# A change to a kernel

A Trainium2 kernel in raw Bass. Each change is traced through the code before it is run; then its result is given, and at the end why.

## The inputs

From the reference program:

~~~python
D_MODEL = 1024
BATCH = 1
SEQ = 1024
DEPTH = 1
DEC_BATCH = 1
DEC_SEQ = 32
PAST_LEN = 512
CHUNK = 64
N_META = 16
Q_BLOCK = 128
META_PAD = Q_BLOCK - N_META
RET_HEADS = 4
RET_QK_DIM = D_MODEL // 8
RET_V_DIM = D_MODEL // 4
RET_QK_W = RET_HEADS * RET_QK_DIM
RET_V_W = RET_HEADS * RET_V_DIM
FOX_HEADS = 8
FOX_DIM = D_MODEL // 8
FOX_W = FOX_HEADS * FOX_DIM
D_FF = 4 * D_MODEL
ROPE_BASE = 10000.0
EPS = 1e-6
NEG_INF = -1e30
IN_SIZES = (RET_QK_W, RET_QK_W, RET_V_W, RET_V_W, FOX_W, FOX_W, FOX_W, FOX_HEADS, D_MODEL, D_MODEL)
IN_W = 2 * RET_QK_W + 2 * RET_V_W + 3 * FOX_W + FOX_HEADS + 2 * D_MODEL
kernel_name = "hybrid_retention_fox_stream_step"
_drawn_inputs = setup_inputs
def setup_inputs(seed: int = 0) -> dict:
    key = jax.random.key(seed)
    ks = jax.random.split(key, 20)
    nrm = jax.random.normal
    x_prompt = nrm(ks[0], (BATCH, SEQ, D_MODEL), jnp.float32)
    x_sample = nrm(ks[1], (DEC_BATCH, DEC_SEQ, D_MODEL), jnp.float32)
    state_ret = 0.3 * nrm(ks[2], (DEPTH, DEC_BATCH, RET_HEADS, RET_QK_DIM, RET_V_DIM), jnp.float32)
    cache_fox_k = nrm(ks[3], (DEPTH, DEC_BATCH, PAST_LEN, FOX_HEADS, FOX_DIM), jnp.float32)
    cache_fox_v = nrm(ks[4], (DEPTH, DEC_BATCH, PAST_LEN, FOX_HEADS, FOX_DIM), jnp.float32)
    b_forget = jnp.linspace(1.0, 5.0, FOX_HEADS, dtype=jnp.float32)[None, :] + 0.1 * nrm(ks[5], (DEPTH, FOX_HEADS), jnp.float32)
    cache_fox_logf = jax.nn.log_sigmoid(
        b_forget[:, None, None, :] + 0.5 * nrm(ks[6], (DEPTH, DEC_BATCH, PAST_LEN, FOX_HEADS), jnp.float32))
    meta_tokens = nrm(ks[7], (N_META, D_MODEL), jnp.float32)
    norm1_g = 1.0 + 0.02 * nrm(ks[8], (DEPTH, D_MODEL), jnp.float32)
    w_in = nrm(ks[9], (DEPTH, D_MODEL, IN_W), jnp.float32) * D_MODEL ** -0.5
    q_norm_g = 1.0 + 0.02 * nrm(ks[10], (DEPTH, FOX_DIM), jnp.float32)
    k_norm_g = 1.0 + 0.02 * nrm(ks[11], (DEPTH, FOX_DIM), jnp.float32)
    ret_gn_g = 1.0 + 0.02 * nrm(ks[12], (DEPTH, RET_V_W), jnp.float32)
    w_ret_out = nrm(ks[13], (DEPTH, RET_V_W, D_MODEL), jnp.float32) * RET_V_W ** -0.5
    w_fox_out = nrm(ks[14], (DEPTH, FOX_W, D_MODEL), jnp.float32) * FOX_W ** -0.5
    w_o = nrm(ks[15], (DEPTH, D_MODEL, D_MODEL), jnp.float32) * D_MODEL ** -0.5
    norm2_g = 1.0 + 0.02 * nrm(ks[16], (DEPTH, D_MODEL), jnp.float32)
    w_ff1 = nrm(ks[17], (DEPTH, D_MODEL, D_FF), jnp.float32) * D_MODEL ** -0.5
    w_ff2 = nrm(ks[18], (DEPTH, D_FF, D_MODEL), jnp.float32) * D_FF ** -0.5
    return {"x_prompt": x_prompt, "x_sample": x_sample, "state_ret": state_ret,
            "cache_fox_k": cache_fox_k, "cache_fox_v": cache_fox_v, "cache_fox_logf": cache_fox_logf,
            "meta_tokens": meta_tokens, "norm1_g": norm1_g, "w_in": w_in, "b_forget": b_forget,
            "q_norm_g": q_norm_g, "k_norm_g": k_norm_g, "ret_gn_g": ret_gn_g,
            "w_ret_out": w_ret_out, "w_fox_out": w_fox_out, "w_o": w_o, "norm2_g": norm2_g,
            "w_ff1": w_ff1, "w_ff2": w_ff2}
def setup_inputs(seed=0):
    import zlib
    import numpy as np
    out = dict(_drawn_inputs(seed))
    spreads = {}
    factors = {'q_norm_g': 186.898, 'ret_gn_g': 22.17, 'norm2_g': 9.279}
    for name, (base, spread) in spreads.items():
        noise = np.random.default_rng([zlib.crc32(name.encode()), seed]).standard_normal(out[name].shape)
        drawn = base * np.exp(spread * noise) if base else spread * noise
        out[name] = __import__('jax').numpy.asarray(drawn.astype(out[name].dtype))
    for name, factor in factors.items():
        out[name] = (out[name] * factor).astype(out[name].dtype)
    return out
~~~

## The kernel

This version passes the check below. Parts that the changes do not touch are left out, as marked.

~~~python
from contextlib import ExitStack
import concourse.bass as bass
from concourse import mybir
F32 = mybir.dt.float32
F32R = mybir.dt.float32r
ALU = mybir.AluOpType
ACT = mybir.ActivationFunctionType
AX = mybir.AxisListType
P = 128
D = 1024
KC = D // P
SEQ = 1024
NT = SEQ // P
NS = 32
NM = 16
NPAST = 512
NC = NPAST // P
TOUT = SEQ + NS
TALL = TOUT + NM
TPAD = (NT + 1) * P
NQ = NT + 1
FH = 8
RH = 4
RV = 256
# ... lines 25 to 28 left out
UNIT = 1024
NB = 2
MB = 6
def hybrid_step(nc, x_prompt, x_sample, state_ret, cache_k, cache_v, cache_logf, meta, norm1_g, w_in,
# ... lines 33 to 36 left out
    def sb(name, shape, dt=F32, stack=ctx):
        return stack.enter_context(nc.sbuf_tensor(name, shape, dt))
    def sem(name):
        return ctx.enter_context(nc.semaphore(name))
# ... lines 41 to 46 left out
    ck = cache_k.rearrange("l b t h d -> (l b t) (h d)")
    cv = cache_v.rearrange("l b t h d -> (l b t) (h d)")
# ... lines 49 to 59 left out
    pk = p_k.rearrange("l b t h d -> (l b t) (h d)")
    pv = p_v.rearrange("l b t h d -> (l b t) (h d)")
    plf = p_logf.rearrange("l b t h -> (l b t) h")
    sk = s_k.rearrange("l b t h d -> (l b t) (h d)")
    sv = s_v.rearrange("l b t h d -> (l b t) (h d)")
# ... lines 65 to 67 left out
    pq = dram("q_rows", (NM + SEQ, D))
    sq = dram("q_rows_sample", (NS, D))
    prv = dram("rv_rows", (NM + SEQ, D))
    srv = dram("rv_rows_sample", (NS, D))
    rot = dram("rotated", (8, P, TALL))
    gates = dram("gates", (3 * KC, P, TOUT))
    negc = dram("neg_cumsum", (FH, SEQ + NM + NPAST + NS))
    foxT = dram("fox_out_T", (KC, P, TOUT))
    retT = dram("ret_out_T", (KC, P, TOUT))
    hrow = dram("h_rows", (TOUT, D))
    xh = sb("act_hi", [P, KC, TPAD], F32R)
    xl = sb("act_lo", [P, KC, TPAD], F32R)
    raw = sb("w_raw", [P, 2, UNIT])
# ... lines 81 to 89 stand in the diff
    lsum = sb("row_sum", [P, 2])
    linv = sb("row_sum_inv", [P, 2])
    bfT = sb("b_forget_col", [FH, 1])
    def arena(sizes):
        with ExitStack() as s:
            return [sb(n, shape, dt, s) for n, shape, dt in sizes]
    xt, xn, g1, xsq = arena([("x_rows", [P, NQ, D], F32), ("xn_rows", [P, 2, D], F32), ("norm1_bc", [P, D], F32), ("x_squares", [P, 2, D], F32)])
    lfc, cosT, sinT, gq, gk, cst, crow, lfr, ncum, _, junk, lf, _, rows = arena([
        ("lf_tmp", [FH, 2, TALL], F32), ("cos", [P, TALL], F32), ("sin", [P, TALL], F32),
        ("gq_bc", [P, P], F32), ("gk_bc", [P, P], F32), ("cumsum", [FH, TALL + NPAST], F32),
# ... lines 100 to 115 stand in the diff
        ("rv_rows_sb", [P, NT, RV], F32), ("rv_rows_m", [NM, RV], F32), ("rv_rows_s", [NS, RV], F32),
        ("y_raw", [P, NQ, RV], F32), ("bn_stats", [P, NQ, 8], F32), ("ret_gate_T", [P, 2, TOUT], F32),
        ("attention_end", [P, 312], F32), ("sample_state", [P, RV], F32), ("rqT", [P, TALL], F32),
        ("rkT", [P, TALL], F32), ("decay", [P, 264], F32)])
    _, _, _, araw0, _, mtmp, _, araw1 = arena([
        ("stage_kept2", [P, 2, TALL], F32), ("merged_T_kept", [P, KC, TOUT], F32), ("ret_state_kept", [P, RV], F32),
        ("ret_out_back0", [P, 3, TOUT], F32), ("x_again_kept", [P, 3008], F32), ("gated", [P, 2, 352], F32),
        ("kept", [P, 1504], F32), ("ret_out_back1", [P, 3, TOUT], F32)])
    hsb, hn, xrow, g2, hsq = arena([("h_sb", [P, NQ, D], F32), ("hn_rows", [P, 2, D], F32),
                               ("x_again", [P, 2, NQ, 256], F32), ("norm2_bc", [P, D], F32), ("h_squares", [P, 2, D], F32)])
    yT, hback, yout, uh, ul, relu, usq = arena([
        ("y_T", [P, KC, TOUT], F32), ("h_back", [P, 2, D], F32), ("y_rows", [P, 2, D], F32),
        ("u_hi", [P, 4, TOUT], F32R), ("u_lo", [P, 4, TOUT], F32R), ("relu", [P, 2, 352], F32), ("u", [P, 2, 352], F32)])
    pt = ctx.enter_context(nc.psum_tensor("ps_turn", [P, 2, 512], F32))
    with ExitStack() as narrow:
        pd = narrow.enter_context(nc.psum_tensor("ps_dense", [P, NB, 512], F32))
        ps = narrow.enter_context(nc.psum_tensor("ps_scores", [P, 3 * 512], F32))
        po = narrow.enter_context(nc.psum_tensor("ps_out", [P, 512], F32))
    pm = ctx.enter_context(nc.psum_tensor("ps_mlp", [P, MB, 512], F32))
    w_in_s = [sem(f"w_landed{i}") for i in range(2)]
    w_hi_s = sem("w_hi_ready")
    w_lo_s = sem("w_lo_ready")
# ... lines 138 to 144 stand in the diff
    a_ssq = sem("ssq_ready")
    a_root = sem("root_ready")
    v_norm = sem("rows_normed")
    t_done = [sem("turned0"), sem("turned1")]
# ... lines 149 to 153 left out
    class At:
        def __init__(self, first, step=0, i=None):
            self.first, self.step, self.i = first, step, i
        def __add__(self, k):
            return At(self.first + k, self.step, self.i)
        def __sub__(self, k):
            return self + (-k)
        def mod(self, m):
            assert self.i is None or self.step % m == 0
            return self.first % m
        def times(self, m, plus=0):
            return At(self.first * m + plus, self.step * m, self.i).v
        @property
        def v(self):
            return self.first if self.i is None else self.i * self.step + self.first
# ... lines 169 to 172 left out
    U_GB, N_GB = U_TURN + 3 * FH, N_TURN + 9 * FH
# ... lines 174 to 183 left out
    ST_GB = ST_TURN + 64 * FH
# ... lines 185 to 187 left out
    def bank(n):
# ... lines 189 to 191 left out
    def load_unit(sp, u, src):
        wait(sp, w_lo_s, (u - 1).v)
        k = src.shape[1]
        sp.dma_start(raw[:, u.mod(2), :].rearrange("p (k m) -> p k m", k=k), src).then_inc(w_in_s[u.mod(2)], 16)
    def split_hi(act, u, n):
        act.wait_ge(w_in_s[u.mod(2)], At(u.first // 2, u.step // 2, u.i).times(16, 16))
# ... lines 198 to 203 left out
    def turned_piece(pe, n, us, c, w, part, hi=xh, lo=xl, kc=KC, m0=0, parts=3):
        if part == 0:
            wait(pe, bank_free, (n - ((MB if in_mlp(n) else NB) - 1)).v)
        width = UNIT // kc
        a, b = (x[:, us, :].rearrange("p (k m) -> p k m", m=width) for x in (wh, wl))
        each = 3 * kc // parts
        for x in range(part * each, (part + 1) * each):
            k = x // 3
            lhs, rhs = ((b, hi), (a, lo), (a, hi))[x % 3]
            mm = nc.tensor.matmul(bank(n)[:, 0:w], lhs[:, k, m0:m0 + P], rhs[:, k, c:c + w],
                                  start=(x == 0), stop=(x == 3 * kc - 1))
        if part == parts - 1:
            mm.then_inc(mm_done, 1)
    def turned_step(pe, n, us, c, w, **kw):
        turned_piece(pe, n, us, c, w, 0, parts=1, **kw)
    def strip_step(pe, n, u, i):
        wait(pe, bank_free, (n - 1).v)
        for k in range(KC):
# ... lines 222 to 224 left out
            for q, (lhs, rhs) in enumerate(((xh, b), (xl, a), (xh, a))):
                mm = nc.tensor.matmul(pd[:, n.mod(NB), 0:256], lhs[:, k, t], rhs,
                                      start=(k == 0 and q == 0), stop=(k == KC - 1 and q == 2))
        mm.then_inc(mm_done, 1)
    def link(dve, ins, chain):
        ins.then_inc(dch, 1)
        chain[0] = chain[0] + 1
        dve.wait_ge(dch, chain[0].v)
    def root_end(dve, w, scale, chain, c0=0):
# ... lines 234 to 236 left out
        link(dve, nc.vector.tensor_tensor(t, e, v, ALU.mult), chain)
        link(dve, nc.vector.tensor_scalar(e, t, -0.5, 1.5, ALU.mult, ALU.add), chain)
        link(dve, nc.vector.scalar_tensor_tensor(o, rr, scale, e, ALU.mult, ALU.mult), chain)
    def turn_rows_pe(pe, rows_ap, i, a_base, norm_base):
        pe.wait_ge(v_norm, norm_base + i + 1)
        for g in range(2):
            wait(pe, a_lo, a_base + max(2 * i + g - 1, 0))
            for c in range(4):
                mm = nc.tensor.transpose(pt[:, g, c * P:c * P + P],
                                         rows_ap[:, i % 2, (4 * g + c) * P:(4 * g + c + 1) * P], ident[:])
            mm.then_inc(t_done[g], 1)
    def resplit_hi(j, src):
        c, w = O3[j]
        for k in range(KC):
            nc.scalar.copy(xh[:, k, c:c + w], src[k][:, c:c + w]).then_inc(a_hi, 1)
    def resplit_lo(dve, j, src, base):
        c, w = O3[j]
        for k in range(KC):
            dve.wait_ge(a_hi, base + KC * j + k + 1)
            nc.vector.tensor_tensor(xl[:, k, c:c + w], src[k][:, c:c + w], xh[:, k, c:c + w], ALU.subtract).then_inc(a_lo, 1)
# ... lines 257 to 267 left out
    def turn_rows_act(act, i, t_base):
        for g in range(2):
            act.wait_ge(t_done[g], t_base[g] + i + 1)
            nc.scalar.copy(act_cols(xh, i, g), pt[:, g, :].rearrange("p (c t) -> p c t", c=4)).then_inc(a_hi, 1)
    def turn_rows_dve(dve, i, h_base):
        for g in range(2):
            dve.wait_ge(a_hi, h_base + 2 * i + g + 1)
            nc.vector.tensor_tensor(act_cols(xl, i, g), pt[:, g, :].rearrange("p (c t) -> p c t", c=4),
                                    act_cols(xh, i, g), ALU.subtract).then_inc(a_lo, 1)
    def att_groups():
        out = []
# ... lines 279 to 285 stand in the diff
        return out
    GROUPS = att_groups()
    PER_BANK = [sum(g[2] == b for g in GROUPS) for b in range(2)]
    T_ATT = [NQ + 1, NQ + 1]
    T_NORM2 = [T_ATT[b] + FH * PER_BANK[b] for b in range(2)]
# ... lines 291 to 295 left out
    NKEY = SEQ + NM
    def turn_prologue(q):
        if q < 2:
            return [(qrow[:, 4 * q + x, :], x * P, P) for x in range(4)], [(qT[:, 512 * q:512 * q + 512], 0, 512)]
        if q < 4:
            z = q - 2
# ... lines 302 to 336 stand in the diff
    D_GQ, D_COL = P, 2 * P
    C_KP, C_KM, C_KS, C_GP, C_GS = range(5)
    RT_GROUPS = [(e, [(e, 4 * z + x, P) for x in range(4)]) for e in range(2) for z in range(2)]
    RT_GROUPS.append((None, [(0, NT, P), (1, NT, P)]))
# ... lines 341 to 346 left out
    stored = sem("stored")
    unit_v = sem("rotated_ready")
    lf_raw = sem("logf_raw")
    lf_e = sem("logf_exp")
# ... lines 351 to 356 stand in the diff
    m_done = sem("max_done")
    e_done = sem("exp_done")
    p_done = sem("probs_ready")
# ... lines 360 to 389 left out
    def _(sp):
        sp.dma_start(ident[:], c_ident).then_inc(const_in, 16)
# ... lines 392 to 396 left out
        sp.dma_start(maskf[:], c_mask).then_inc(const_in, 16)
# ... lines 398 to 405 left out
        sp.dma_start(xt[NS:NS + NM, NT, :], meta).then_inc(x_in[NT], 16)
# ... lines 407 to 412 left out
        strip_units(At(U_STRIP + 2), slice(W_FQ + 256, W_FQ + 512))
        sp.wait_ge(a_lo, A_NORM1)
        for dst, src in ((crow[:], clf.rearrange("(c p) h -> p c h", p=P)), (gq[:], q_norm_g[0].partition_broadcast(P)),
                         (gk[:], k_norm_g[0].partition_broadcast(P)), (cosT[:], c_cos), (sinT[:], c_sin)):
            sp.dma_start(dst, src).then_inc(small_in, 16)
        for s in range(2, 4):
            strip_units(At(U_STRIP + 2 * s), slice(W_FQ + 256 * s, W_FQ + 256 * s + 256))
        for kind in range(1, 4):
            with sp.Fori(0, 2) as i:
                for s in range(2):
# ... lines 423 to 436 stand in the diff
        def turn_unit(h, q):
            load_unit(sp, At(U_TURN + 3 * h.first + q, 3 * h.step, h.i),
# ... lines 439 to 444 stand in the diff
        sp.wait_ge(stored, 12 * ST_STRIP)
        load_v(At(0))
        turn_unit(At(0), 2)
        def next_head(h):
            turn_unit(h + 1, 0)
            turn_unit(h + 1, 1)
            sp.wait_ge(s_done, h.times(9, 1))
# ... lines 452 to 455 left out
        with sp.Fori(0, FH // 2 - 1) as i:
            for b in range(2):
                next_head(At(b, 2, i))
        next_head(At(FH - 2))
# ... lines 460 to 463 left out
        def load_gate(x, kind):
            sp.wait_ge(bank_free, N_FOX + 3 * (x - 1))
            sp.dma_start(stage[:, x % 2, 0:TOUT], gates[3 * (x % 8) + kind]).then_inc(g_in[x % 2], 16)
        def load_ret_qk(r):
            for dst, src in ((rqT[:], rot[r]), (rkT[:], rot[RH + r]), (dec[:], c_decay[r])):
                sp.dma_start(dst, src).then_inc(ld_r, 16)
        def load_ret_v(r):
            c = slice(r * RV, r * RV + RV)
            for dst, src in ((rvrow[:], prv[NM:, c].rearrange("(i p) d -> p i d", p=P)), (rvm[:], prv[0:NM, c]),
                             (rvs[:], srv[:, c])):
                sp.dma_start(dst, src).then_inc(ld_rv, 16)
        def load_ret_gate(r):
            for dst, src in ((s0s[:], st_in[r]), (rgT[:, 0, :], gates[6 * r]), (rgT[:, 1, :], gates[6 * r + 3])):
                sp.dma_start(dst, src).then_inc(ld_s, 16)
# ... lines 478 to 483 left out
        sp.wait_ge(s_done, 9 * (FH - 1) + 1)
# ... lines 485 to 569 left out
    def _(pool):
        nc.gpsimd.memset(xt[:, NT, :], 0.0).then_inc(pad_ok, 1)
        def store_strip(s, prompt, sample, c, normed, n=None):
# ... lines 573 to 576 left out
            src = rows[:, s.mod(2)]
            pool.dma_start(prompt[NM:, c].rearrange("(i p) d -> p i d", p=P), src[:, 0:NT, :]).then_inc(stored, 16)
            pool.wait_ge(stored, s.times(ST_STRIP, 16))
            pool.dma_start(sample[:, c], src[0:NS, NT, :]).then_inc(stored, 16)
            pool.dma_start(prompt[0:NM, c], src[NS:NS + NM, NT, :]).then_inc(stored, 16)
            pool.wait_ge(stored, s.times(ST_STRIP, ST_STRIP))
        def store_logf():
            pool.wait_ge(s_read, 1)
            pool.dma_start(negc, ncum[:]).then_inc(lf_st, 16)
            pool.wait_ge(lf_r, 1)
            pool.dma_start(plf[NM:, :].rearrange("(i p) h -> p i h", p=P), lfr[:, 0:NT, :]).then_inc(lf_st, 16)
            pool.dma_start(slf, lfr[0:NS, NT, :]).then_inc(lf_st, 16)
            pool.dma_start(plf[0:NM, :], lfr[NS:NS + NM, NT, :]).then_inc(lf_st, 16)
# ... lines 590 to 601 left out
        with pool.Fori(0, FH // 2) as i:
            for b in range(2):
                h = At(b, 2, i)
                pool.wait_ge(unit_v, h.times(1, 1))
                pool.dma_start(row_of(rot, h), stage[:, b, :]).then_inc(stored, 16)
                pool.wait_ge(stored, h.times(64, ST_TURN + 16))
                pool.wait_ge(bank_free, h.times(9, N_TURN + 6))
                pool.dma_start(row_of(gates, h, 3, 0), stage[:, 1 - b, 0:TOUT]).then_inc(stored, 16)
                pool.wait_ge(stored, h.times(64, ST_TURN + 32))
                pool.wait_ge(o_read, h.times(9, O0 + 9))
                pool.dma_start(row_of(foxT, h), fst[:]).then_inc(stored, 16)
                pool.wait_ge(stored, h.times(64, ST_TURN + 48))
                pool.wait_ge(bank_free, h.times(9, N_TURN + 9))
                pool.dma_start(row_of(gates, h, 3, 1), stage[:, b, 0:TOUT]).then_inc(stored, 16)
# ... lines 616 to 618 left out
        def ret_head(r, gb):
            def store_gb(q):
                pool.wait_ge(bank_free, r.times(12, N_GB + 3 * q + 3))
                pool.dma_start(row_of(gates, r, 12, 3 * q + 2), stage[:, q % 2, 0:TOUT]).then_inc(stored, 16)
# ... lines 623 to 643 left out
        for s in range(4):
            c = slice(256 * s, 256 * s + 256)
            pool.wait_ge(bank_free, N_WO + NQ * (s + 1))
            pool.dma_start(hrow[0:SEQ, c].rearrange("(i p) d -> p i d", p=P), hsb[:, 0:NT, c]).then_inc(h_st, 16)
            pool.dma_start(hrow[SEQ:, c], hsb[0:NS, NT, c]).then_inc(h_st, 16)
# ... lines 649 to 652 left out
    def _(pe):
# ... lines 654 to 663 left out
        for j, (c, w) in enumerate(T3):
# ... lines 665 to 669 left out
        def logf_turns():
            pe.wait_ge(small_in, 80)
            for c in range(NC):
                mm = nc.tensor.transpose(pt[0:FH, 0, c * P:c * P + P], crow[:, c, :], ident[:])
            mm.then_inc(t_done[0], 1)
            pe.wait_ge(lf_ok, 1)
            for i in range(NQ):
                w = P if i < NT else NS + NM
                mm = nc.tensor.transpose(pt[0:w, 1, FH * i:FH * i + FH], lf[:, i * P:i * P + w], ident[0:FH, 0:FH])
            mm.then_inc(t_done[1], 1)
        for s in range(1, 4):
            strip(At(U_STRIP + 2 * s), At(N_STRIP + NQ * s))
            if s == 1:
                logf_turns()
        for kind in range(1, 4):
# ... lines 685 to 691 stand in the diff
            if j < 0:
                for src, c, n in turn_prologue(blocks)[0]:
# ... lines 694 to 702 stand in the diff
                pe.wait_ge(t_read[b], h.times(PER_BANK[b], T_READ0[b] + sum(x[2] == b for x in GROUPS[:g])))
        def scores(h, j):
            pe.wait_ge(s_read, h.times(9, S0 + j))
            if j == 0:
                turned_before(h, 6)
            if j < NT:
# ... lines 709 to 723 stand in the diff
            for g in step_groups(j)[:2]:
                tgroup(h, g)
        def weigh(h, j):
            gs = step_groups(j)
            for g in gs[2:]:
                tgroup(h, g)
            early = [b for g in gs[:2] for b in GROUPS[g][1]]
            turned_before(h, gs[:2][-1] + 1)
            if j == 0:
                pe.wait_ge(ld_v, h.times(64, 64))
# ... lines 734 to 746 stand in the diff
            c, w = (T3 if x == 0 else O3)[j]
            u = At(U_TURN + 3 * h.first + x, 3 * h.step, h.i)
            if p % 9 == 0:
                pe.wait_ge(w_lo_s, (u + 1).v)
            turned_piece(pe, At(N_TURN + 9 * h.first + p // 3, 9 * h.step, h.i), ring(u), c, w, p % 3)
        for head in range(FH):
# ... lines 753 to 770 left out
        def ret_a(r, c):
            c0, m = CH[c]
            if c:
                pe.wait_ge(r_ad, r.times(NCH, c))
                nc.tensor.matmul(ps[0:m, 0:m], rkT[:, c0:c0 + m], rqT[:, c0:c0 + m], start=True, stop=True)
            nc.tensor.transpose(pt[0:m, 0, 0:P], rkT[:, c0:c0 + m], ident[:]).then_inc(r_a, 1)
        def ret_b(r, c):
            c0, m = CH[c]
# ... lines 779 to 782 left out
            mm = nc.tensor.matmul(ps[:, 1024:1024 + RV], kd[0:m, c % 2, :], v, start=True, stop=True)
            if c == 0:
                mm.then_inc(r_b, 1)
            else:
                st = s0s if c == NCH - 1 else state
                nc.tensor.matmul(ps[0:m, 512:512 + RV], sTd[0:m, c % 2, 0:m], v, start=True, stop=False)
                nc.tensor.matmul(ps[0:m, 512:512 + RV], qg[:, c % 2, 0:m], st[:], start=False, stop=True).then_inc(r_b, 1)
# ... lines 790 to 796 left out
        def ret_head(r, fox):
# ... lines 798 to 812 left out
            for q, (e, tiles) in enumerate(RT_GROUPS):
                if q >= 2:
                    pe.wait_ge(r_tr, r.times(5, q - 1))
                for x, (ee, i, w) in enumerate(tiles):
                    mm = nc.tensor.transpose(pt[:, q % 2, P * x:P * x + w], yraw[0:w, i, ee * P:ee * P + P], ident[0:w, 0:w])
                mm.then_inc(r_t, 1)
# ... lines 819 to 866 left out
        def turn_y(i):
            w = P if i < NT else NS
            pe.wait_ge(bank_free, N_MLP + 7 * G_N + 12 + 8 * (third_of(i) + 1))
            for g in range(2):
                if i:
                    pe.wait_ge(y_rd, 2 * i + g - 1)
                for c in range(4):
                    mm = nc.tensor.transpose(pt[0:w, g, c * P:c * P + P], yT[:, 4 * g + c, i * P:i * P + w], ident[:])
                mm.then_inc(t_done[g], 1)
# ... lines 876 to 890 left out
    def _(act):
        def square1(i):
            act.wait_ge(x_in[i], 16 if i < NT else 32)
            wait(act, a_ssq, i - 1)
            nc.scalar.activation(xsq[:, i % 2, :], xt[:, i, :], ACT.Square, accum_out=stat[:, 0, i:i + 1]).then_inc(a_ssq, 1)
# ... lines 896 to 921 left out
        def log_gates():
            act.wait_ge(lf_raw, 1)
            nc.scalar.activation(lfc[:, 0, :], lfc[:, 1, :], ACT.Exp, scale=-1.0).then_inc(e_done, 1)
            act.wait_ge(e_done, 1)
            nc.scalar.activation(lfc[:, 1, :], lfc[:, 0, :], ACT.Ln, bias=1.0).then_inc(lf_e, 1)
        def logf_rows():
            act.wait_ge(t_done[1], NQ + 1)
            nc.scalar.copy(lfr[:, 0:NT, :], pt[:, 1, 0:NT * FH].rearrange("p (i h) -> p i h", h=FH)).then_inc(t_read[1], 1)
            nc.scalar.copy(lfr[0:NS + NM, NT, :], pt[0:NS + NM, 1, NT * FH:NQ * FH]).then_inc(lf_r, 1)
        def strip(s, root, squares):
            u, n = At(U_STRIP + 2 * s.first, 2 * s.step, s.i), At(N_STRIP + NQ * s.first, NQ * s.step, s.i)
# ... lines 933 to 939 left out
        def head_squares(s, n):
            for i in range(NQ):
                act.wait_ge(bank_free, (n + i + 1).v)
                for e in range(2):
                    ins = nc.scalar.activation(junk[:, 2 * i + e, :], rows[:, s.mod(2), i, e * P:e * P + P], ACT.Square,
                                               accum_out=stat[:, 0, 2 * i + e:2 * i + e + 1])
            ins.then_inc(ssq2, 1)
# ... lines 947 to 954 left out
        strip(At(9), False, False)
        with act.Fori(0, 3) as i:
            for s in range(2):
# ... lines 958 to 966 stand in the diff
                    act.wait_ge(t_done[1], h.times(PER_BANK[1], T_ATT[1] + nth(g) + 1))
                    read_group(lambda o, i_: nc.scalar.copy(o, i_), g).then_inc(t_read[1], 1)
        def turn_split(h, x):
            split_hi(act, At(U_TURN + 3 * h.first + x, 3 * h.step, h.i),
                     At(N_TURN + 9 * h.first + 3 * x - 6, 9 * h.step, h.i))
        with act.Fori(0, FH // 2) as i:
# ... lines 973 to 982 left out
        def open_gate(x, i=None, step=0):
            act.wait_ge(g_in[x % 2], At(16 * (x // 2 + 1), 8 * step, i).v)
            nc.scalar.activation(stage[:, x % 2, 0:TOUT], stage[:, x % 2, 0:TOUT], ACT.Sigmoid).then_inc(g_ok, 1)
        def ret_head(r, fox):
            def split(x):
                split_hi(act, At(U_GB + 4 * r.first + x, 4, r.i), At(N_GB + 12 * r.first + 3 * x - 6, 12, r.i))
# ... lines 989 to 1030 left out
        for i in range(NQ):
            act.wait_ge(bank_free, N_WO + 3 * NQ + i + 1)
            wait(act, a_ssq, NQ + i - 1)
            nc.scalar.activation(hsq[:, i % 2, :], hsb[:, i, :], ACT.Square, accum_out=stat[:, 0, i:i + 1]).then_inc(a_ssq, 1)
# ... lines 1035 to 1041 left out
        def mlp_group(g, tail):
            for q in range(4):
                split_hi(act, At(U_MLP + q + 2, 8, g), At(N_MLP + 3 * q, G_N, g))
                for j, (c, w) in enumerate(O3):
# ... lines 1046 to 1048 left out
                    nc.scalar.activation(relu[:, par, 0:w], bank(n)[:, 0:w], ACT.Relu).then_inc(u_relu, 1)
# ... lines 1050 to 1057 left out
        with act.Fori(0, 7) as g:
            mlp_group(g, False)
        mlp_group(7, True)
    @block.vector
# ... lines 1062 to 1069 stand in the diff
            nc.vector.tensor_scalar(stat[:, 1, c], stat[:, 0, c], 1.0 / D, EPS, ALU.mult, ALU.add).then_inc(ms_ok, 1)
            dve.wait_ge(a_root, b + 1)
            root_end(dve, 3, 1.0, ch, 3 * b)
        def norm_row(i, src, dst, gain, t_base):
            if i >= 2:
                for g in range(2):
                    dve.wait_ge(t_done[g], t_base[g] + i - 1)
            nc.vector.scalar_tensor_tensor(dst[:, i % 2, :], src[:, i, :], stat[:, 5, i:i + 1], gain[:],
                                           ALU.mult, ALU.mult).then_inc(v_norm, 1)
        def forget_read(j):
# ... lines 1080 to 1082 left out
            nc.vector.tensor_scalar(lf[:, c:c + w], pd[0:FH, (N_FF + j) % NB, 0:w], bfT[:, 0:1], None, ALU.add).then_inc(bank_free, 1)
# ... lines 1084 to 1108 left out
        def logf_rest():
            dve.wait_ge(small_in, 80)
            dve.wait_ge(lf_e, 1)
            link(dve, nc.vector.memset(lfc[:, 0, :], 1.0), ch)
# ... lines 1113 to 1115 left out
            dve.wait_ge(t_done[0], NQ + 1)
            nc.vector.tensor_copy(cst[:, NKEY:NKEY + NPAST], pt[0:FH, 0, :]).then_inc(t_read[0], 1)
            dve.wait_ge(t_read[0], 1)
            nc.vector.tensor_tensor_scan(cst[:, 0:NM], one[:, 0:NM], lf[:, TOUT:TALL], 0.0, ALU.mult, ALU.add).then_inc(o_read, 1)
            dve.wait_ge(o_read, 1)
            link(dve, nc.vector.tensor_tensor_scan(cst[:, NM:NKEY], one[:, 0:SEQ], lf[:, 0:SEQ], cst[:, NM - 1:NM], ALU.mult, ALU.add), ch)
            link(dve, nc.vector.tensor_tensor_scan(cst[:, NKEY:NKEY + NPAST], one[:, 0:NPAST], cst[:, NKEY:NKEY + NPAST], 0.0, ALU.mult, ALU.add), ch)
            link(dve, nc.vector.tensor_tensor_scan(cst[:, NKEY + NPAST:], one[:, 0:NS], lf[:, SEQ:TOUT], cst[:, NKEY + NPAST - 1:NKEY + NPAST], ALU.mult, ALU.add), ch)
            nc.vector.tensor_scalar(ncum[:], cst[:], -1.0, None, ALU.mult).then_inc(s_read, 1)
        def strip(s, gain=None, scale=None):
            u, n = At(U_STRIP + 2 * s.first, 2 * s.step, s.i), At(N_STRIP + NQ * s.first, NQ * s.step, s.i)
            for i in range(NQ):
                if i == 0:
                    wait(dve, stored, s.times(ST_STRIP, -ST_STRIP) if s.i is not None or s.first > 1 else 0)
# ... lines 1130 to 1134 left out
                if i == 0:
                    dve.wait_ge(ssq2, s.v)
                    nc.vector.tensor_scalar(stat[:, 1, :], stat[:, 0, :], 1.0 / P, EPS, ALU.mult, ALU.add).then_inc(ssq_v, 1)
                if i == 1:
                    dve.wait_ge(a_root, (s + 3).v)
                    root_end(dve, 18, scale, ch)
                if 1 <= i <= 3:
                    for x in range(3 * i - 3, 3 * i):
                        for e in range(2):
                            r = rows[:, 1 - s.mod(2), x, e * P:e * P + P]
                            ins = nc.vector.scalar_tensor_tensor(r, r, stat[:, 5, 2 * x + e:2 * x + e + 1], gain[:], ALU.mult, ALU.mult)
                if i == 3:
                    ins.then_inc(strip_ok, 1)
        for s in range(1, 5):
# ... lines 1149 to 1154 stand in the diff
            for s in range(2):
                strip(At(5 + s, 2, i), gk, 1.0)
            assert ch[0].first == c0.first + 10
        ch[0] = At(c0.first + 20)
        strip(At(9))
        with dve.Fori(0, 3) as i:
# ... lines 1161 to 1179 stand in the diff
                if GROUPS[g][2] == 0:
                    dve.wait_ge(t_done[0], h.times(PER_BANK[0], T_ATT[0] + nth(g) + 1))
                    read_group(lambda o, i_: nc.vector.tensor_copy(o, i_), g).then_inc(t_read[0], 1)
        def out_read(h, j):
# ... lines 1184 to 1187 left out
            nc.vector.tensor_copy(fst[:, j * P:j * P + w], po[:, 0:w]).then_inc(o_read, 1)
        def turn_split(h, x):
            split_lo(dve, At(U_TURN + 3 * h.first + x, 3 * h.step, h.i))
        def turn_read(h, t):
            x, j = t // 3, t % 3
            c, w = (T3 if x == 0 else O3)[j]
            n = At(N_TURN + 9 * h.first + t, 9 * h.step, h.i)
            slot = (h.first + x) % 2
# ... lines 1196 to 1199 left out
            if x:
                nc.vector.tensor_copy(stage[:, slot, c:c + w], z).then_inc(bank_free, 1)
                return
            tmp = rtmp[:, n.mod(2)]
# ... lines 1204 to 1207 left out
            ins = nc.vector.tensor_tensor(stage[:, slot, c:c + w], tmp[:, 0, 0:w], tmp[:, 1, 0:w], ALU.add)
            if j == 2:
                ins.then_inc(unit_v, 1)
        c0 = ch[0]
# ... lines 1212 to 1218 stand in the diff
                maxes(h, 0)
                turn_read(h, 1)
                for j in range(1, 9):
                    scale_probs(h, j - 1)
# ... lines 1223 to 1228 left out
                    out_read(h, j - 1)
                    if j in (2, 4, 6):
                        turn_split(h, {2: 2, 4: 3, 6: 4}[j])
                scale_probs(h, 8)
# ... lines 1233 to 1239 stand in the diff
            if c >= 2:
                dve.wait_ge(r_b, r.times(NCH, c - 1))
            kcol = D_COL + (C_KM if c == 0 else (C_KS if c == NCH - 1 else C_KP))
            if c:
                nc.vector.tensor_tensor(sTd[0:m, c % 2, 0:m], ps[0:m, 0:m], dec[0:m, 0:m], ALU.mult)
                nc.vector.tensor_tensor(qg[:, c % 2, 0:m], rqT[:, c0_:c0_ + m], dec[:, D_GQ:D_GQ + m], ALU.mult)
            nc.vector.tensor_scalar(kd[0:m, c % 2, :], pt[0:m, 0, 0:P], dec[0:m, kcol:kcol + 1], None, ALU.mult).then_inc(r_ad, 1)
        def ret_bd(r, c):
            c0_, m = CH[c]
            dve.wait_ge(r_b, r.times(NCH, c + 1))
            U = ps[:, 1024:1024 + RV]
# ... lines 1251 to 1254 left out
            nc.vector.tensor_copy(yraw[0:m, i, :], ps[0:m, 512:512 + RV])
            link(dve, nc.vector.bn_stats(bns[0:m, i, 0:6], ps[0:m, 512:512 + RV]), ch)
            st, gcol = (s0s, C_GS) if c == NCH - 1 else (state, C_GP)
            nc.vector.scalar_tensor_tensor(st[:], st[:], dec[:, D_COL + gcol:D_COL + gcol + 1], U, ALU.mult, ALU.add)
            nc.vector.bn_aggr(bns[0:m, i, 6:8], bns[0:m, i, 0:6]).then_inc(r_bd, 1)
            dve.wait_ge(r_bd, r.times(NCH, c + 1))
        def gated(n, gate_count, slot, m, c, w, first):
            dve.wait_ge(g_ok, gate_count)
            dve.wait_ge(mm_done, (n + 1).v)
            z, gt = pd[:, n.mod(NB), 0:w], stage[:, slot, c:c + w]
            if first:
# ... lines 1266 to 1269 left out
            nc.vector.tensor_tensor(m, m, mtmp[:, n.mod(2), 0:w], ALU.add).then_inc(m_ok, 1)
        def ret_head(r, fox):
            def read(t):
                q, (c, w) = t // 3, O3[t % 3]
                n = At(N_GB + 12 * r.first + t, 12, r.i)
# ... lines 1275 to 1281 left out
                nc.vector.tensor_copy(stage[:, q % 2, c:c + w], pd[:, n.mod(NB), 0:w]).then_inc(bank_free, 1)
# ... lines 1283 to 1302 left out
            nc.vector.tensor_scalar(stat[:, 1, 0:NQ], bns[:, :, 7], 1.0, EPS, ALU.mult, ALU.add).then_inc(r_v, 1)
# ... lines 1304 to 1307 left out
            for i in range(NQ):
                m = P if i < NT else NS
                ins = nc.vector.tensor_scalar(yraw[0:m, i, :], yraw[0:m, i, :], bns[0:m, i, 6:7], stat[0:m, 5, i:i + 1],
                                              ALU.subtract, ALU.mult)
            ins.then_inc(r_n, 1)
# ... lines 1313 to 1315 left out
            for q, (e, tiles) in enumerate(RT_GROUPS):
                dve.wait_ge(r_t, r.times(5, q + 1))
                gain = lambda ee: gnT[:, bass.ds(r.times(2, ee), 1)]
                if e is not None:
                    t0 = tiles[0][1] * P
                    ins = nc.vector.scalar_tensor_tensor(rgT[:, e, t0:t0 + 512], pt[:, q % 2, :], gain(e),
                                                         rgT[:, e, t0:t0 + 512], ALU.mult, ALU.mult)
                else:
                    for ee in range(2):
                        ins = nc.vector.scalar_tensor_tensor(rgT[:, ee, SEQ:TOUT], pt[:, q % 2, P * ee:P * ee + NS],
                                                             gain(ee), rgT[:, ee, SEQ:TOUT], ALU.mult, ALU.mult)
                ins.then_inc(r_tr, 1)
# ... lines 1328 to 1351 left out
        def norm2_batch(b):
            dve.wait_ge(a_ssq, NQ + 3 * b + 3)
            c = slice(3 * b, 3 * b + 3)
            nc.vector.tensor_scalar(stat[:, 1, c], stat[:, 0, c], 1.0 / D, EPS, ALU.mult, ALU.add).then_inc(r_v, 1)
# ... lines 1356 to 1361 left out
        for s in range(4):
# ... lines 1363 to 1365 left out
            for i in range(NQ):
# ... lines 1367 to 1375 left out
                nc.vector.tensor_tensor(hsb[0:m, i, 256 * s:256 * s + 256], pd[0:m, n.mod(NB), 0:256],
                                        xrow[0:m, s % 2, i, :], ALU.add).then_inc(bank_free, 1)
# ... lines 1378 to 1390 left out
        def mlp_group(g, tail):
# ... lines 1392 to 1401 left out
            def accumulate(q, m, j, step):
# ... lines 1403 to 1407 left out
                nc.vector.tensor_tensor(y, y, bank(n)[:, 0:w], ALU.add).then_inc(bank_free, 1)
# ... lines 1409 to 1425 left out
        def y_out(i):
# ... lines 1427 to 1430 left out
            for g in range(2):
                dve.wait_ge(t_done[g], T_FIN[g] + i + 1)
                nc.vector.tensor_tensor(yout[0:w, i % 2, 512 * g:512 * g + 512], pt[0:w, g, :],
                                        hback[0:w, i % 2, 512 * g:512 * g + 512], ALU.add).then_inc(y_rd, 1)
# ... lines 1435 to 1445 left out
def shape_constants():
    import numpy as np
    f = np.float32
    ident = np.eye(P, dtype=f)
# ... lines 1450 to 1487 left out
~~~

## The check

Each version is built for the chip and then run in the instruction-level simulator with its race detector on. The run must end, and the outputs must be finite and agree with the reference within bounds. A version can fail by a data race, a semaphore race, a deadlock, NaN or inf, wrong values, a read of memory that it has not written, or a refusal by the build. The simulator fills memory that was never written with NaN and refuses most reads of bytes that still belong to an earlier tile.

## Change 1, to the kernel above

~~~diff
--- before.py
+++ after.py
@@ -81,9 +81,7 @@
     wh = sb("w_hi", [P, 4, UNIT], F32R)
     wl = sb("w_lo", [P, 4, UNIT], F32R)
     ident = sb("ident", [P, P])
-    identr = sb("ident_r", [P, P], F32R)
     maskf = sb("mask", [P, P])
-    maskr = sb("mask_r", [P, P], F32R)
     stat = sb("stat", [P, 8, 18])
     gnT = sb("gn_gain", [P, KC])
     mx = sb("neg_max", [P, 2])
@@ -100,16 +98,16 @@
         ("cache_lf_rows", [P, NC, FH], F32), ("logf_rows", [P, NQ, FH], F32),
         ("neg_cumsum_sb", [FH, SEQ + NM + NPAST + NS], F32), ("norm1_end", [P, 6520], F32),
         ("row_squares", [P, 18, P], F32), ("logf_T", [FH, TALL], F32), ("values_end", [P, 208], F32), ("strip_rows", [P, 2, NQ, 256], F32)])
-    (stage, _, _, prob, qT, pT, kcT, rtmp, kT, qrow, qsrow, krow, kmrow, ksrow, kcrow, ncr, vrow, vmrow, vsrow, vcrow,
-     fst) = arena([
+    (stage, _, _, prob, qT, pT, kcT, rtmp, kT, qrow, mix, krow, kcrow, ncr, vrow, vmrow, vsrow, vcrow,
+     fst, _, ncm) = arena([
         ("stage", [P, 2, TALL], F32), ("cos_kept", [P, TALL], F32), ("sin_kept", [P, TALL], F32),
         ("probs", [P, 2, SEQ + NM], F32), ("fqT", [P, TOUT], F32), ("probsT", [P, NT + 1, P], F32),
         ("fkcT", [P, NPAST], F32), ("rot_tmp", [P, 2, 2, 360], F32), ("fkT", [P, SEQ + NM + NS], F32),
-        ("fq_rows", [P, NT, P], F32), ("fq_rows_s", [NS, P], F32), ("fk_rows", [P, NT, P], F32),
-        ("fk_rows_m", [NM, P], F32), ("fk_rows_s", [NS, P], F32), ("fk_rows_c", [P, NC, P], F32),
-        ("negc_rows", [P, SEQ + NM + NPAST + NS], F32), ("fv_rows", [P, NT, P], F32), ("fv_rows_m", [NM, P], F32), ("fv_rows_s", [NS, P], F32),
+        ("fq_rows", [P, NT, P], F32), ("few_rows", [P, P], F32), ("fk_rows", [P, NT, P], F32),
+        ("fk_rows_c", [P, NC, P], F32),
+        ("negc_rows", [P, SEQ + NM + NPAST + NS], F32), ("fv_rows", [P, NT, P], F32), ("fv_rows_m", [P, P], F32), ("fv_rows_s", [P, P], F32),
         ("fv_rows_c", [P, NC, P], F32),
-        ("fox_stage", [P, TOUT], F32)])
+        ("fox_stage", [P, TOUT], F32), ("ret_loads", [P, 3848], F32), ("negc_masked", [P, TOUT], F32)])
     (_, mT, state, sTd, kd, qg, rvrow, rvm, rvs, yraw, bns, rgT, _, s0s, rqT, rkT, dec) = arena([
         ("stage_kept", [P, 2, TALL], F32), ("merged_T", [P, KC, TOUT], F32), ("ret_state", [P, RV], F32),
         ("scores_T", [P, 2, P], F32), ("k_decayed", [P, 2, P], F32), ("q_decayed", [P, 2, P], F32),
@@ -138,7 +136,6 @@
     mm_done = sem("dense_done")
     bank_free = sem("dense_read")
     const_in = sem("const_landed")
-    const_ok = sem("const_ready")
     pad_ok = sem("pad_zeroed")
     x_in = [sem(f"x_landed{i}") for i in range(NQ)]
     dch = sem("dve_chain")
@@ -279,7 +276,7 @@
         for q in range(6):
             out.append((-1, q, len(out) % 2))
         for j in range(NT):
-            blocks = list(range(j + 1)) + [NT]
+            blocks = [NT] + list(range(j + 1))
             for b in range(0, len(blocks), 4):
                 out.append((j, blocks[b:b + 4], len(out) % 2))
         out.append((NT, list(range(NC + 1)), len(out) % 2))
@@ -302,35 +299,26 @@
             return ([(krow[:, 4 * z + x, :], x * P, P) for x in range(4)],
                     [(kT[:, NM + 512 * z:NM + 512 * z + 512], 0, 512)])
         if q == 4:
-            return ([(kcrow[:, 0, :], 0, P), (qsrow[:], P, NS), (kmrow[:], P + 32, NM), (ksrow[:], P + 64, NS)],
-                    [(kcT[:, 0:P], 0, P), (qT[:, SEQ:TOUT], P, NS), (kT[:, 0:NM], P + 32, NM),
-                     (kT[:, NKEY:NKEY + NS], P + 64, NS)])
+            return ([(kcrow[:, 0, :], 0, P), (mix[:], P, P)],
+                    [(kcT[:, 0:P], 0, P), (qT[:, SEQ:TOUT], P, NS), (kT[:, NKEY:NKEY + NS], P + 32, NS),
+                     (kT[:, 0:NM], P + 64, NM)])
         return [(kcrow[:, x + 1, :], x * P, P) for x in range(3)], [(kcT[:, P:], 0, 3 * P)]
-    def prob_block(j, b):
-        if j == NT:
-            return b * P, (P if b < NC else NS)
-        return (0, NM) if b == NT else (NM + b * P, P)
+    def prob_col(j, b):
+        return b * P if j == NT else (0 if b == NT else NM + b * P)
+    def turned_at(j, b):
+        return b if j == NT else (0 if b == NT else b + 1)
+    S_ROWS = slice(P - NS, P)
+    def att_shape(j):
+        return (slice(0, P), NM + P * (j + 1)) if j < NT else (S_ROWS, NPAST + NS)
     def read_group(eng_copy, g):
         j, blocks, bank = GROUPS[g]
         if j < 0:
             for dst, c, w in turn_prologue(blocks)[1]:
                 last = eng_copy(dst, pt[:, bank, c:c + w])
             return last
-        if j == NT:
-            eng_copy(pT[:, 0, 0:NS], pt[:, bank, 0:NS])
-            eng_copy(pT[:, 1:NC, 0:NS], pt[:, bank, P:P + 3 * NS].rearrange("p (b w) -> p b w", b=3))
-            return eng_copy(pT[0:NS, NC, 0:NS], pt[0:NS, bank, P + 3 * NS:P + 4 * NS])
-        width = P
-        full = [b for b in blocks if prob_block(j, b)[1] == P]
-        if full:
-            n = len(full)
-            last = eng_copy(pT[:, full[0]:full[0] + n, 0:width],
-                            pt[:, bank, 0:n * width].rearrange("p (b w) -> p b w", b=n))
-        for x, b in enumerate(blocks):
-            k = prob_block(j, b)[1]
-            if k != P:
-                last = eng_copy(pT[0:k, b, 0:width], pt[0:k, bank, x * width:x * width + width])
-        return last
+        w = NS if j == NT else P
+        i0, m = turned_at(j, blocks[0]), len(blocks)
+        return eng_copy(pT[:, i0:i0 + m, 0:w], pt[:, bank, 0:m * w].rearrange("p (b w) -> p b w", b=m))
     S0, E0, O0 = 1, 1, 1
     CH = [(TOUT, NM)] + [(i * P, P) for i in range(NT)] + [(SEQ, NS)]
     NCH = len(CH)
@@ -351,6 +339,7 @@
     lf_ok = sem("logf_ready")
     lf_r = sem("logf_rows_ready")
     lf_st = sem("logf_stored")
+    few_ok = sem("few_rows_zero")
     ld_qk = sem("qk_landed"); ld_v = sem("v_landed"); ld_n = sem("negc_landed")
     s_done = sem("scores_done")
     s_read = sem("scores_read")
@@ -423,14 +412,14 @@
                     strip_units(At(U_STRIP + 8 * kind + 2 * s, 4, i), bass.ds(i * 512 + (cols[kind] + 256 * s), 256))
         def load_qk(h):
             hc = bass.ds(h.times(P), P)
-            for dst, src in ((qrow[:], pq[NM:, hc].rearrange("(i p) d -> p i d", p=P)), (qsrow[:], sq[:, hc]),
-                             (krow[:], pk[NM:, hc].rearrange("(i p) d -> p i d", p=P)), (kmrow[:], pk[0:NM, hc]),
-                             (ksrow[:], sk[:, hc]), (kcrow[:], ck[:, hc].rearrange("(i p) d -> p i d", p=P))):
+            for dst, src in ((qrow[:], pq[NM:, hc].rearrange("(i p) d -> p i d", p=P)), (mix[0:NS, :], sq[:, hc]),
+                             (krow[:], pk[NM:, hc].rearrange("(i p) d -> p i d", p=P)), (mix[64:64 + NM, :], pk[0:NM, hc]),
+                             (mix[32:32 + NS, :], sk[:, hc]), (kcrow[:], ck[:, hc].rearrange("(i p) d -> p i d", p=P))):
                 sp.dma_start(dst, src).then_inc(ld_qk, 16)
         def load_v(h):
             hc = bass.ds(h.times(P), P)
-            for dst, src in ((vrow[:], pv[NM:, hc].rearrange("(i p) d -> p i d", p=P)), (vmrow[:], pv[0:NM, hc]),
-                             (vsrow[:], sv[:, hc]), (vcrow[:], cv[:, hc].rearrange("(i p) d -> p i d", p=P))):
+            for dst, src in ((vrow[:], pv[NM:, hc].rearrange("(i p) d -> p i d", p=P)), (vmrow[0:NM, :], pv[0:NM, hc]),
+                             (vsrow[0:NS, :], sv[:, hc]), (vcrow[:], cv[:, hc].rearrange("(i p) d -> p i d", p=P))):
                 sp.dma_start(dst, src).then_inc(ld_v, 16)
             row = negc[bass.ds(h.v, 1), :].rearrange("a n -> (a n)")
             sp.dma_start(ncr[:], row.partition_broadcast(P)).then_inc(ld_n, 16)
@@ -439,6 +428,7 @@
                       win[:, :, bass.ds(h.times(P, (W_RQ, W_RG, W_GA)[q]), P)])
         sp.wait_ge(stored, 8 * ST_STRIP)
         sp.wait_ge(lf_st, 64)
+        sp.wait_ge(few_ok, 1)
         load_qk(At(0))
         turn_unit(At(0), 0)
         turn_unit(At(0), 1)
@@ -685,7 +675,6 @@
             for s in range(4):
                 strip(At(U_STRIP + 8 * kind + 2 * s), At(N_STRIP + NQ * (4 * kind + s)))
         T_READ0 = (1, 1)
-        pe.wait_ge(const_ok, 1)
         def tgroup(h, g):
             j, blocks, bank = GROUPS[g]
             pe.wait_ge(t_read[bank], h.times(PER_BANK[bank], T_READ0[bank] + nth(g)))
@@ -694,9 +683,11 @@
                     mm = nc.tensor.transpose(pt[:, bank, c:c + n], src, ident[0:n, 0:n])
             else:
                 for x, b in enumerate(blocks):
-                    c, k = prob_block(j, b)
-                    m, o = (NS, P + (x - 1) * NS) if j == NT and x else (P, x * P)
-                    mm = nc.tensor.transpose(pt[0:k, bank, o:o + m], prob[0:m, j % 2, c:c + k], ident[0:m, 0:m])
+                    p = prob[:, j % 2, prob_col(j, b):prob_col(j, b) + P]
+                    if j == NT:
+                        mm = nc.tensor.matmul(pt[:, bank, x * NS:x * NS + NS], p, ident[:, S_ROWS], start=True, stop=True)
+                    else:
+                        mm = nc.tensor.transpose(pt[:, bank, x * P:x * P + P], p, ident[:])
             mm.then_inc(t_done[bank], 1)
         def turned_before(h, g):
             for b in range(2):
@@ -709,15 +700,11 @@
                 n = NM + P * (j + 1)
                 for a in range(0, n, 512):
                     b = min(n, a + 512)
-                    d0 = max(a, n - P)
-                    mm = nc.tensor.matmul(ps[:, a:b], qT[:, j * P:j * P + P], kT[:, a:b], start=True, stop=(d0 >= b))
-                    if d0 < b:
-                        mm = nc.tensor.matmul(ps[:, d0:b], identr[:], maskr[:, d0 - n + P:b - n + P], start=False, stop=True)
+                    mm = nc.tensor.matmul(ps[:, a:b], qT[:, j * P:j * P + P], kT[:, a:b], start=True, stop=True)
             else:
-                q = qT[:, SEQ:TOUT]
-                nc.tensor.matmul(ps[0:NS, 0:512], q, kcT[:], start=True, stop=True)
-                nc.tensor.matmul(ps[0:NS, 512:512 + NS], q, kT[:, NKEY:NKEY + NS], start=True, stop=False)
-                mm = nc.tensor.matmul(ps[0:NS, 512:512 + NS], ident[:, 0:NS], maskr[:, 0:NS].bitcast(F32), start=False, stop=True)
+                q = qT[:, TOUT - P:TOUT]
+                nc.tensor.matmul(ps[:, 0:512], q, kcT[:], start=True, stop=True)
+                mm = nc.tensor.matmul(ps[:, 512:512 + NS], q, kT[:, NKEY:NKEY + NS], start=True, stop=True)
             mm.then_inc(s_done, 1)
         def turn_probs(h, j):
             pe.wait_ge(p_done, h.times(9, j + 1))
@@ -734,13 +721,13 @@
             pe.wait_ge(o_read, h.times(9, O0 + j))
             w = NS if j == NT else P
             if j == NT:
-                parts = [(b, vcrow[:, b, :], pT[:, b, 0:w]) for b in range(NC)] + [(NC, vsrow[:], pT[0:NS, NC, 0:w])]
+                parts = [(b, vcrow[:, b, :]) for b in range(NC)] + [(NC, vsrow[:])]
             else:
-                parts = [(b, vrow[:, b, :], pT[:, b, 0:w]) for b in range(j + 1)] + [(NT, vmrow[:], pT[0:NM, NT, 0:w])]
-            for x, (b, v, p) in enumerate(parts):
+                parts = [(NT, vmrow[:])] + [(b, vrow[:, b, :]) for b in range(j + 1)]
+            for x, (b, v) in enumerate(parts):
                 if b not in early and parts[x - 1][0] in early:
                     turned_before(h, gs[-1] + 1)
-                mm = nc.tensor.matmul(po[:, 0:w], v, p, start=(x == 0), stop=(x == len(parts) - 1))
+                mm = nc.tensor.matmul(po[:, 0:w], v, pT[:, turned_at(j, b), 0:w], start=(x == 0), stop=(x == len(parts) - 1))
             mm.then_inc(o_done, 1)
         def piece(h, p):
             x, j = p // 9, p // 3 % 3
@@ -958,9 +945,9 @@
                 strip(At(10 + s, 2, i), False, False)
         def exps(h, j):
             act.wait_ge(m_done, h.times(9, j + 1))
-            m, n = (P, NM + P * (j + 1)) if j < NT else (NS, NPAST + NS)
-            nc.scalar.activation(prob[0:m, j % 2, 0:n], prob[0:m, j % 2, 0:n], ACT.Exp, bias=mx[0:m, j % 2:j % 2 + 1],
-                                 accum_out=lsum[0:m, j % 2:j % 2 + 1]).then_inc(e_done, 1)
+            m, n = att_shape(j)
+            nc.scalar.activation(prob[m, j % 2, 0:n], prob[m, j % 2, 0:n], ACT.Exp, bias=mx[m, j % 2:j % 2 + 1],
+                                 accum_out=lsum[m, j % 2:j % 2 + 1]).then_inc(e_done, 1)
         def reads(h, gs):
             for g in gs:
                 if GROUPS[g][2] == 1:
@@ -1062,8 +1049,6 @@
     def _(dve):
         ch = [At(0)]
         dve.wait_ge(const_in, 48)
-        nc.vector.tensor_copy(identr[:], ident[:])
-        nc.vector.tensor_copy(maskr[:], maskf[:]).then_inc(const_ok, 1)
         def norm1_batch(b):
             dve.wait_ge(a_ssq, 3 * b + 3)
             c = slice(3 * b, 3 * b + 3)
@@ -1149,6 +1134,12 @@
             strip(At(s), gq, SCALE)
             if s == 1:
                 logf_rest()
+            if s == 2:
+                dve.wait_ge(t_done[1], NQ + 1)
+                dve.wait_ge(a_ssq, NQ)
+                for tile in (mix, vmrow, vsrow):
+                    ins = nc.vector.memset(tile[:], 0.0)
+                ins.then_inc(few_ok, 1)
         c0 = ch[0]
         with dve.Fori(0, 2) as i:
             ch[0] = At(c0.first, 10, i)
@@ -1161,19 +1152,27 @@
             for s in range(2):
                 strip(At(10 + s, 2, i))
         def maxes(h, j):
-            dve.wait_ge(s_done, h.times(9, j + 1))
-            m, n = (P, NM + P * (j + 1)) if j < NT else (NS, NPAST + NS)
+            m, n = att_shape(j)
             if j == 0:
                 dve.wait_ge(ld_n, h.times(16, 16))
-            z, k0 = prob[0:m, j % 2, 0:n], (NKEY if j == NT else 0)
-            nc.vector.tensor_tensor(z, ps[0:m, 0:n], ncr[0:m, k0:k0 + n], ALU.add).then_inc(s_read, 1)
+                blocks = [P, NT, P]
+                nc.vector.tensor_tensor(ncm[:, 0:SEQ].rearrange("p (b w) -> p b w", w=P),
+                                        ncr[:, NM:NKEY].rearrange("p (b w) -> p b w", w=P),
+                                        maskf[:].unsqueeze(1).to_broadcast(blocks), ALU.add)
+                link(dve, nc.vector.tensor_tensor(ncm[S_ROWS, SEQ:TOUT], ncr[S_ROWS, NKEY + NPAST:], maskf[S_ROWS, S_ROWS],
+                                                  ALU.add), ch)
+            dve.wait_ge(s_done, h.times(9, j + 1))
+            z = prob[m, j % 2, 0:n]
+            k0, d, c = (0, n - P, P * j) if j < NT else (NKEY, NPAST, SEQ)
+            nc.vector.tensor_tensor(z[:, 0:d], ps[m, 0:d], ncr[m, k0:k0 + d], ALU.add)
+            nc.vector.tensor_tensor(z[:, d:n], ps[m, d:n], ncm[m, c:c + n - d], ALU.add).then_inc(s_read, 1)
             dve.wait_ge(s_read, h.times(9, S0 + j + 1))
-            nc.vector.tensor_reduce(mx[0:m, j % 2:j % 2 + 1], z, AX.X, ALU.max, negate=True).then_inc(m_done, 1)
+            nc.vector.tensor_reduce(mx[m, j % 2:j % 2 + 1], z, AX.X, ALU.max, negate=True).then_inc(m_done, 1)
         def scale_probs(h, j):
             dve.wait_ge(e_done, h.times(9, E0 + j + 1))
-            m, n = (P, NM + P * (j + 1)) if j < NT else (NS, NPAST + NS)
-            link(dve, nc.vector.reciprocal(linv[0:m, j % 2:j % 2 + 1], lsum[0:m, j % 2:j % 2 + 1]), ch)
-            nc.vector.tensor_scalar(prob[0:m, j % 2, 0:n], prob[0:m, j % 2, 0:n], linv[0:m, j % 2:j % 2 + 1], None,
+            m, n = att_shape(j)
+            link(dve, nc.vector.reciprocal(linv[m, j % 2:j % 2 + 1], lsum[m, j % 2:j % 2 + 1]), ch)
+            nc.vector.tensor_scalar(prob[m, j % 2, 0:n], prob[m, j % 2, 0:n], linv[m, j % 2:j % 2 + 1], None,
                                     ALU.mult).then_inc(p_done, 1)
         def reads(h, gs):
             for g in gs:
@@ -1212,7 +1211,7 @@
         with dve.Fori(0, FH // 2) as i:
             for b in range(2):
                 h = At(b, 2, i)
-                ch[0] = At(c0.first + 9 * b, 18, i)
+                ch[0] = At(c0.first + 10 * b, 20, i)
                 reads(h, range(3))
                 turn_read(h, 0)
                 reads(h, range(3, 6))
@@ -1233,7 +1232,7 @@
                 reads(h, step_groups(8))
                 turn_read(h, 8)
                 out_read(h, 8)
-        ch[0] = At(c0.first + 9 * FH)
+        ch[0] = At(c0.first + 10 * FH)
         def ret_ad(r, c):
             c0_, m = CH[c]
             dve.wait_ge(r_a, r.times(NCH, c + 1))
~~~

### Trace

1. Hunks in order.
 - `identr`, `maskr` and `const_ok` go (tiles, copies, PE wait).
 - `few_rows` (`mix`) replaces three row tiles; `vmrow` and `vsrow` grow to 128 rows; `ret_loads` and `negc_masked` (`ncm`) are appended.
 - `att_groups` puts block `NT` first; `turn_prologue` q 4, `prob_col`, `turned_at`, `S_ROWS`, `att_shape` and `read_group` are rewritten.
 - `few_ok` is new; `load_qk` and `load_v` get new destinations.
 - `tgroup`, `scores` and `weigh` work on 128 rows, the sample on partitions 96 to 127.
 - `exps`, `maxes` and `scale_probs` use `att_shape`; memsets follow strip 2; the chain goes from 9 to 10 per head.

2. Layout of the attention arena, in fp32 per partition: `fkT` ends at 11600, `fq_rows` 12624, `few_rows` 12752, `fk_rows` 13776, `fk_rows_c` 14288, `negc_rows` 15872, `fv_rows` 16896, `fv_rows_m` 17024, `fv_rows_s` 17152, `fv_rows_c` 17664, `fox_stage` 18720, `ret_loads` 22568, `negc_masked` 23624. The strip arena ends at 22528: `norm1_end` 7816 to 14336, `row_squares` to 16640, `logf_T` to 17712, `strip_rows` from 17920.

3. Does it fit? Bytes outside the arenas: `xh`+`xl` 73728, `raw` 8192, `wh`+`wl` 32768, `ident`+`maskf` 1024, `stat` 576, `gnT` 32, and `mx`, `lsum`, `linv`, `bfT` 28, giving 116348. The arena is 94496, so the sum is 210844. The Trainium skill's SBUF page gives about 208 KiB usable, 212992. About 2.1 KB remain, enough for padding of the small tiles. Dropping the two constants paid back 1024 bytes.

4. Does `ncm` (22568 to 23624) meet another arena? Strips end at 22528, retention at 21640, merge and MLP at 22400. Nothing else lives there. The retention loads `s0s`, `rqT`, `rkT`, `dec` (18976 to 21640) fall in `ret_loads`, which attention does not touch.

5. Are the memsets clear of live data? `mix` at 12624 lies in `xsq` (12288 to 14336), written only by ACT Square; `dve.wait_ge(a_ssq, NQ)` covers all nine. `vmrow` and `vsrow` lie in `lf` (16640 to 17712). PE reads `lf` in `logf_turns`, whose last transpose raises `t_done[1]` to 10, the value awaited. The DVE scans of `lf` ran in `logf_rest` at s=1, each followed by a wait. `junk` stops at 16640, so later strips leave the zeros alone.

6. Could `t_done[1] >= 10` or `a_ssq >= 9` be met by a different increment? Further `t_done[1]` increments come from attention, which needs `ld_qk`, which SP issues after `few_ok`. Further `a_ssq` increments belong to norm 2. Could the waits hang? PE's `logf_turns` needs `lf_ok` and `small_in`, both before the memsets; `t_done[0]` is already awaited in `logf_rest`. No cycle.

7. Other moved tiles at the first head: `load_qk` fills 11600 to 14288, entirely in `norm1_end`, where the old layout reached into `row_squares`. `load_v` fills 14288 to 17664, the end of `norm1_end`, `row_squares` and `logf_T`, after 12 strips stored. `fst` 17664 to 18720 touches strip slot 0 as its old place 17920 to 18976 did; the extra 256 words are the end of `logf_T` and `values_end`, both dead.

8. Prologue group 4: `mix` rows 0:32 sample q, 32:64 sample k, 64:80 meta k, 80:128 zero by memset. The transpose writes bank columns 128 to 256; reads at P, P+32, P+64 match the loads. Nothing unwritten is read.

9. Blocks: j=0 is [NT,0]; columns 0:128 and 16:144, n=144. j=3 is [NT,0,1,2],[3]. j=7 is [NT,0,1,2],[3..6],[7]; last columns 912:1040 = n. `turned_at` gives 0; 1..8, contiguous in each group, so one copy of m blocks suffices. Group counts per step equal the old ones (21 in all), so `PER_BANK`, `T_NORM2` and `t_read` counts hold. In `weigh` j=7, `early` holds NT,0..6 and block 7 triggers `turned_before(h, gs[-1] + 1)`.

10. Values in the widened products: slot 0 of `pT` rows 16:128 hold prompt probabilities, finite, against zero rows of `vmrow`. The loads write only `vmrow[0:NM, :]` and `vsrow[0:NS, :]`, so zeros persist over heads.

11. Sample step: `q = qT[:, 928:1056]` puts the 32 sample queries on output partitions 96:128. `prob[96:128, 0, 0:544]` is written; the matmul reads all 128 partitions up to column 640. Were the rest written? Slot 0 was last filled by j=6 with n=912 on all rows, so finite. The product with `ident[:, 96:128]` selects rows 96:128 and multiplies the others by zero. Five outputs of 32 columns are single-matmul groups at disjoint columns, so a bit clear by `start=True` loses nothing (PSUM page: bits, not data). `pT[:, 4]` rows 32:128 meet zeros in `vsrow`.

12. Next write to `prob` slot 0 is head h+1, j=0. Group 20 is in bank 0, and DVE itself waits its `t_done[0]` in `reads(h, step_groups(8))` first. For `pT`, PE turns step j after `weigh` j-1, and matmuls complete in program order, so the copies come after those reads.

13. `maxes`: j=0 has d=16, n=144, `ncm` columns 0:128 = `ncr[16:144]` + mask. j=7: d=912, c=896. j=8: d=512, c=1024, width 32. The old mask came through an identity as mask[q,k]; `maskf[96:128, 96:128]` is the same triangle provided the mask is the plain causal one its use at `[0:NS]` also implies. SBUF input pairs start at 0/0 or 96/96, so the two-input quadrant hazard is absent. At most one PSUM input each.

14. DVE read after write: the Trainium skill's VectorE page says program order does not make it safe. The `ncm` adds are followed by `link`, whose `dch` wait sits before the first use; the two writes of `z` are followed by `s_read` on the later one, with a wait. VectorE is a strict FIFO, so the earlier write is covered. PE's reuse of `ps` waits on that same `s_read`, after both reads.

15. Chain: nine `scale_probs` links plus one in `maxes(h, 0)` make 10; bases `10 * b`, step 20, end `10 * FH` agree.

16. Removed waits: `const_ok` guarded only `identr` and `maskr` for PE. `ident` reaches PE through `v_norm`, raised by DVE after `const_in` 48; DVE reads `maskf` after that same wait. Whether an unprinted line still names a removed tile cannot be seen.

17. `ncr` and `vmrow` reload waits are in left-out lines; their last readers (`maxes` j=8, `weigh`) keep their positions and counts.

18. Weighing: no fault found. The riskiest new access is the memset of `vmrow`/`vsrow` over `logf_T`, closed by `dve.wait_ge(t_done[1], NQ + 1)`; next is the space sum, with about 2 KB left. The forecast is a pass.

Verdict before the run: it passes the check (chance of passing: 85 in 100).

### Result

The version passed the check. It also gave the right result on a Trainium2 chip.

## Why change 1 passed

A near version failed with a data race:

~~~text
RaceCondition: Single-core race (core 0)
WRITE(negc_masked) without proper synchronization with prior op READ(strip_rows) that updates stored to 752, but this WRITE only waited on stored >= 736. The prior op is SDMA packets on SWDGE queue 0 (qPoolDynamic) engines 0,1,2,3,4,5,6,7,8,9,10,11,12,13,14,15 (#50 on engine 0).
Prior Instruction I-835 :  PL DMACopy out=[dt.float32@rv_rows_sample_set:R[Pool_tmp_833][[1024, 32], [1, 256]], R64[Pool_bcreg1_lo:Pool_bcreg1_hi]] in=[dt.float32@strip_rows_set+4352:[[4608, 32], [1, 256]], R64[Pool_bcreg1_lo:Pool_bcreg1_hi]] queue=qPoolDynamic mode=Copy oob_is_err=True cce_op=AluOpType.bypass single_packet=False ant_dge_precooked=False  update:S[stored]+=16
[cut]
~~~

From that version to this one:

~~~diff
--- before.py
+++ after.py
@@ -108,5 +108,5 @@
         ("negc_rows", [P, SEQ + NM + NPAST + NS], F32), ("fv_rows", [P, NT, P], F32), ("fv_rows_m", [P, P], F32), ("fv_rows_s", [P, P], F32),
         ("fv_rows_c", [P, NC, P], F32),
-        ("fox_stage", [P, TOUT], F32), ("ret_loads", [P, 3000], F32), ("negc_masked", [P, TOUT], F32)])
+        ("fox_stage", [P, TOUT], F32), ("ret_loads", [P, 3848], F32), ("negc_masked", [P, TOUT], F32)])
     (_, mT, state, sTd, kd, qg, rvrow, rvm, rvs, yraw, bns, rgT, _, s0s, rqT, rkT, dec) = arena([
         ("stage_kept", [P, 2, TALL], F32), ("merged_T", [P, KC, TOUT], F32), ("ret_state", [P, RV], F32),
~~~

The riskiest new buffer is `ncm`, which DVE writes in `maxes(h, 0)` while Pool may still be storing the last strips. The arenas overlay the same bytes, and the SP wait printed before `load_v(At(0))`, `sp.wait_ge(stored, 12 * ST_STRIP)`, reaches only 576. With ST_STRIP 48, all 16 strips need 768.

In words per partition, `strip_rows` spans 17920 to 22528. In this version `ret_loads` is `[P, 3848]`, so `negc_masked` spans 22568 to 23624, 40 words past the strips. No ordering with those stores is needed.

The near version's 3000 put `negc_masked` at 21720 to 22776, overlapping 808 words of strip slot 1. The message's READ starts at `strip_rows_set+4352`, word 22272: row NT of slot 1, read by the sample store into `rv_rows_sample`. That store brings `stored` to 752 (15 x 48 + 32, strip 15), while the write had waited only for 736. The write of `ncm[:, 0:SEQ]` (21720 to 22744) covers that row; the message names the buffer but not the writing instruction, so that write is the likely one. How DVE came to know 736 is not visible in the printed lines.

The rule comes from code and message: buffers of overlaid arenas are safe in disjoint words, or behind a wait that covers the last reads and writes of the old bytes.

The trace in hindsight. Step 4 decided it: "Strips end at 22528" against `ncm` at 22568, recounted and correct. The near version's race confirms that this placement carries the result. The byte sum in step 3 (210844 of about 208 KiB) recounts, and the build's acceptance settles the space doubt. Step 16's doubt about an unprinted use of `identr` or `maskr` is settled by the pass. Step 13 assumed a plain causal mask and step 17 rested on left-out waits; the pass agrees with both but does not show those lines.

To carry over. When a scratch buffer is appended to an overlaid arena, compute its start and end in words against every other arena, and where they overlap, check that the writer's wait reaches the last reads and writes of the old bytes, by a DMA or by an engine.
